# Reordering of weight prefetch on the SP queue around attention and the first expert blocks, with one scratch buffer moved and two semaphores merged

A Trainium2 kernel in raw Bass, reviewed for correctness before it was run.

## The reference

~~~python
import math
import jax, jax.numpy as jnp
from jax import lax
import numpy as np
D_MODEL = 1024
BATCH = 1
SEQ = 256
DEPTH = 1
CHUNK = 64
Q_BLOCK = 128
SSM_WIDTH = D_MODEL // 2
SSM_GROUP = 16
SSM_GROUPS = SSM_WIDTH // SSM_GROUP
SSM_STATE = 64
ATT_HEADS = 4
ATT_SUB_DIM = 64
ATT_V_DIM = 2 * ATT_SUB_DIM
ATT_QK_WIDTH = ATT_HEADS * 2 * ATT_SUB_DIM
ATT_V_WIDTH = ATT_HEADS * ATT_V_DIM
IN_WIDTH = SSM_WIDTH + 2 * ATT_QK_WIDTH + ATT_V_WIDTH + 2 * D_MODEL
N_EXPERTS = 32
TOP_K = 4
D_EXPERT = D_MODEL
SWIGLU_ALPHA = 1.702
SWIGLU_LIMIT = 7.0
MOE_BLOCK = 256
RMS_EPS = 1e-6
kernel_name = "hybrid_s5_diffattn_moe_block"
def rms_norm(x, g):
    xf = x.astype(jnp.float32)
    y = xf * lax.rsqrt(jnp.mean(xf * xf, axis=-1, keepdims=True) + RMS_EPS)
    return (y * g.astype(jnp.float32)).astype(x.dtype)
def _complex_linear_combine(left, right):
    a1r, a1i, b1r, b1i = left
    a2r, a2i, b2r, b2i = right
    ar = a2r * a1r - a2i * a1i
    ai = a2r * a1i + a2i * a1r
    br = a2r * b1r - a2i * b1i + b2r
    bi = a2r * b1i + a2i * b1r + b2i
    return (ar, ai, br, bi)
def s5_branch(u, a_re, a_im, log_dt, b_re, b_im, c_re, c_im, d_skip, w_glu, b_glu):
    f32 = jnp.float32
    bsz, seq, _ = u.shape
    ug = u.astype(f32).reshape(bsz, seq, SSM_GROUPS, SSM_GROUP)
    dt = jnp.exp(log_dt.astype(f32))[:, None]
    lr = a_re.astype(f32)
    li = a_im.astype(f32)
    mag = jnp.exp(lr * dt)
    abar_r = mag * jnp.cos(li * dt)
    abar_i = mag * jnp.sin(li * dt)
    den = lr * lr + li * li
    nr = abar_r - 1.0
    ni = abar_i
    coef_r = (nr * lr + ni * li) / den
    coef_i = (ni * lr - nr * li) / den
    br_ = b_re.astype(f32)
    bi_ = b_im.astype(f32)
    bbar_r = coef_r[..., None] * br_ - coef_i[..., None] * bi_
    bbar_i = coef_r[..., None] * bi_ + coef_i[..., None] * br_
    inp_r = jnp.einsum('blgh,gph->blgp', ug, bbar_r)
    inp_i = jnp.einsum('blgh,gph->blgp', ug, bbar_i)
    a_r = jnp.broadcast_to(abar_r, inp_r.shape)
    a_i = jnp.broadcast_to(abar_i, inp_i.shape)
    _, _, st_r, st_i = lax.associative_scan(
        _complex_linear_combine, (a_r, a_i, inp_r, inp_i), axis=1)
    y = (jnp.einsum('blgp,ghp->blgh', st_r, c_re.astype(f32))
         - jnp.einsum('blgp,ghp->blgh', st_i, c_im.astype(f32))
         + d_skip.astype(f32).reshape(SSM_GROUPS, SSM_GROUP) * ug)
    y = jax.nn.gelu(y.reshape(bsz, seq, SSM_WIDTH))
    y = y * jax.nn.sigmoid(y @ w_glu.astype(f32) + b_glu.astype(f32))
    return y.astype(u.dtype)
def diff_attention(q, k, v, q_g, k_g, lq1, lk1, lq2, lk2, subln_g, lambda_init):
    f32 = jnp.float32
    bsz, seq, _ = q.shape
    q = rms_norm(q.reshape(bsz, seq, ATT_HEADS, 2, ATT_SUB_DIM), q_g)
    k = rms_norm(k.reshape(bsz, seq, ATT_HEADS, 2, ATT_SUB_DIM), k_g)
    v = v.reshape(bsz, seq, ATT_HEADS, ATT_V_DIM)
    lam = (jnp.exp(jnp.sum(lq1.astype(f32) * lk1.astype(f32)))
           - jnp.exp(jnp.sum(lq2.astype(f32) * lk2.astype(f32))) + lambda_init)
    n_blocks = seq // Q_BLOCK
    q_blocks = q.reshape(bsz, n_blocks, Q_BLOCK, ATT_HEADS, 2, ATT_SUB_DIM).transpose(1, 0, 2, 3, 4, 5)
    key_chunk = jnp.arange(seq) // CHUNK
    scale = ATT_SUB_DIM ** -0.5
    def one_block(args):
        qblk, bi = args
        qpos = bi * Q_BLOCK + jnp.arange(Q_BLOCK)
        allowed = key_chunk[None, :] <= (qpos // CHUNK)[:, None]
        s = jnp.einsum('bqhtd,bkhtd->bhtqk', qblk, k).astype(f32) * scale
        p = jax.nn.softmax(jnp.where(allowed, s, -jnp.inf), axis=-1)
        w = p[:, :, 0] - lam * p[:, :, 1]
        return jnp.einsum('bhqk,bkhe->bqhe', w.astype(v.dtype), v)
    o = lax.map(one_block, (q_blocks, jnp.arange(n_blocks)))
    o = o.transpose(1, 0, 2, 3, 4).reshape(bsz, seq, ATT_HEADS, ATT_V_DIM)
    o = rms_norm(o, subln_g) * (1.0 - lambda_init)
    return o.reshape(bsz, seq, ATT_V_WIDTH)
def moe_ffn(hn, w_router, b_router, w_up, b_up, w_down, b_down):
    bsz, seq, dm = hn.shape
    xf = hn.reshape(-1, dm)
    n_tok = xf.shape[0]
    logits = (xf @ w_router + b_router).astype(jnp.float32)
    top_v, top_i = lax.top_k(logits, TOP_K)
    top_w = jax.nn.softmax(top_v, axis=-1)
    m = n_tok * TOP_K
    flat_e = top_i.reshape(-1)
    flat_tok = jnp.repeat(jnp.arange(n_tok, dtype=jnp.int32), TOP_K)
    flat_w = top_w.reshape(-1)
    order = jnp.argsort(flat_e)
    sorted_e = flat_e[order]
    counts = jnp.bincount(flat_e, length=N_EXPERTS)
    padded = ((counts + MOE_BLOCK - 1) // MOE_BLOCK) * MOE_BLOCK
    pad_end = jnp.cumsum(padded)
    pad_start = pad_end - padded
    start = jnp.cumsum(counts) - counts
    dest = pad_start[sorted_e] + jnp.arange(m) - start[sorted_e]
    n_rows = ((m + MOE_BLOCK - 1) // MOE_BLOCK) * MOE_BLOCK + N_EXPERTS * MOE_BLOCK
    n_blocks = n_rows // MOE_BLOCK
    row_tok = jnp.zeros((n_rows,), jnp.int32).at[dest].set(flat_tok[order])
    row_w = jnp.zeros((n_rows,), jnp.float32).at[dest].set(flat_w[order])
    block_e = jnp.minimum(
        jnp.searchsorted(pad_end, jnp.arange(n_blocks) * MOE_BLOCK, side='right'), N_EXPERTS - 1)
    xs = xf[row_tok].reshape(n_blocks, MOE_BLOCK, dm)
    def expert_block(args):
        xb, e = args
        hup = xb @ w_up[e] + b_up[e]
        glu = jnp.minimum(hup[:, 0::2], SWIGLU_LIMIT)
        lin = jnp.clip(hup[:, 1::2], -SWIGLU_LIMIT, SWIGLU_LIMIT)
        act = glu * jax.nn.sigmoid(SWIGLU_ALPHA * glu) * (lin + 1.0)
        return act @ w_down[e] + b_down[e]
    ys = lax.map(expert_block, (xs, block_e)).reshape(n_rows, dm)
    out = jnp.zeros_like(xf).at[row_tok].add(ys * row_w[:, None].astype(ys.dtype))
    return out.reshape(bsz, seq, dm)
def setup_inputs(seed: int = 0) -> dict:
    key = jax.random.key(seed)
    ks = jax.random.split(key, 32)
    f32 = jnp.float32
    def nrm(k, shape, scale):
        return jax.random.normal(k, shape, f32) * scale
    G, P, H, S = SSM_GROUPS, SSM_STATE, SSM_GROUP, SSM_WIDTH
    a_im_init = jnp.pi * jnp.arange(P, dtype=f32)
    return {
        "x": nrm(ks[0], (BATCH, SEQ, D_MODEL), 1.0),
        "norm1_g": 1.0 + nrm(ks[1], (DEPTH, D_MODEL), 0.02),
        "w_in": nrm(ks[2], (DEPTH, D_MODEL, IN_WIDTH), D_MODEL ** -0.5),
        "b_gate": nrm(ks[3], (DEPTH, 2 * D_MODEL), 0.01),
        "ssm_a_re": -0.5 + nrm(ks[4], (DEPTH, G, P), 0.01),
        "ssm_a_im": a_im_init + nrm(ks[5], (DEPTH, G, P), 0.01),
        "ssm_log_dt": jax.random.uniform(ks[6], (DEPTH, G), f32, math.log(1e-3), math.log(1e-1)),
        "ssm_b_re": nrm(ks[7], (DEPTH, G, P, H), (2 * H) ** -0.5),
        "ssm_b_im": nrm(ks[8], (DEPTH, G, P, H), (2 * H) ** -0.5),
        "ssm_c_re": nrm(ks[9], (DEPTH, G, H, P), (2 * P) ** -0.5),
        "ssm_c_im": nrm(ks[10], (DEPTH, G, H, P), (2 * P) ** -0.5),
        "ssm_d": nrm(ks[11], (DEPTH, S), 1.0),
        "ssm_w_glu": nrm(ks[12], (DEPTH, S, S), S ** -0.5),
        "ssm_b_glu": nrm(ks[13], (DEPTH, S), 0.01),
        "q_norm_g": 1.0 + nrm(ks[14], (DEPTH, ATT_SUB_DIM), 0.02),
        "k_norm_g": 1.0 + nrm(ks[15], (DEPTH, ATT_SUB_DIM), 0.02),
        "lambda_q1": nrm(ks[16], (DEPTH, ATT_SUB_DIM), 0.1),
        "lambda_k1": nrm(ks[17], (DEPTH, ATT_SUB_DIM), 0.1),
        "lambda_q2": nrm(ks[18], (DEPTH, ATT_SUB_DIM), 0.1),
        "lambda_k2": nrm(ks[19], (DEPTH, ATT_SUB_DIM), 0.1),
        "subln_g": 1.0 + nrm(ks[20], (DEPTH, ATT_V_DIM), 0.02),
        "w_proj_ssm": nrm(ks[21], (DEPTH, S, D_MODEL), S ** -0.5),
        "w_proj_att": nrm(ks[22], (DEPTH, ATT_V_WIDTH, D_MODEL), ATT_V_WIDTH ** -0.5),
        "w_out": nrm(ks[23], (DEPTH, D_MODEL, D_MODEL), D_MODEL ** -0.5),
        "norm2_g": 1.0 + nrm(ks[24], (DEPTH, D_MODEL), 0.02),
        "w_router": nrm(ks[25], (DEPTH, D_MODEL, N_EXPERTS), D_MODEL ** -0.5),
        "b_router": nrm(ks[26], (DEPTH, N_EXPERTS), 0.01),
        "w_up": nrm(ks[27], (DEPTH, N_EXPERTS, D_MODEL, 2 * D_EXPERT), D_MODEL ** -0.5),
        "b_up": nrm(ks[28], (DEPTH, N_EXPERTS, 2 * D_EXPERT), 0.01),
        "w_down": nrm(ks[29], (DEPTH, N_EXPERTS, D_EXPERT, D_MODEL), D_EXPERT ** -0.5),
        "b_down": nrm(ks[30], (DEPTH, N_EXPERTS, D_MODEL), 0.01),
    }
def reference(x, norm1_g, w_in, b_gate, ssm_a_re, ssm_a_im, ssm_log_dt, ssm_b_re, ssm_b_im,
              ssm_c_re, ssm_c_im, ssm_d, ssm_w_glu, ssm_b_glu, q_norm_g, k_norm_g,
              lambda_q1, lambda_k1, lambda_q2, lambda_k2, subln_g, w_proj_ssm, w_proj_att,
              w_out, norm2_g, w_router, b_router, w_up, b_up, w_down, b_down):
    split_at = [SSM_WIDTH,
                SSM_WIDTH + ATT_QK_WIDTH,
                SSM_WIDTH + 2 * ATT_QK_WIDTH,
                SSM_WIDTH + 2 * ATT_QK_WIDTH + ATT_V_WIDTH,
                SSM_WIDTH + 2 * ATT_QK_WIDTH + ATT_V_WIDTH + D_MODEL]
    h = x
    for l in range(DEPTH):
        lambda_init = 0.8 - 0.6 * math.exp(-0.3 * l)
        xn = rms_norm(h, norm1_g[l])
        z = xn @ w_in[l]
        u, q, k, v, g_ssm, g_att = jnp.split(z, split_at, axis=-1)
        y_ssm = s5_branch(u, ssm_a_re[l], ssm_a_im[l], ssm_log_dt[l], ssm_b_re[l], ssm_b_im[l],
                          ssm_c_re[l], ssm_c_im[l], ssm_d[l], ssm_w_glu[l], ssm_b_glu[l])
        y_att = diff_attention(q, k, v, q_norm_g[l], k_norm_g[l], lambda_q1[l], lambda_k1[l],
                               lambda_q2[l], lambda_k2[l], subln_g[l], lambda_init)
        gate_ssm = jax.nn.sigmoid(g_ssm + b_gate[l, :D_MODEL])
        gate_att = jax.nn.sigmoid(g_att + b_gate[l, D_MODEL:])
        mixed = gate_ssm * (y_ssm @ w_proj_ssm[l]) + gate_att * (y_att @ w_proj_att[l])
        h = h + mixed @ w_out[l]
        hn = rms_norm(h, norm2_g[l])
        h = h + moe_ffn(hn, w_router[l], b_router[l], w_up[l], b_up[l], w_down[l], b_down[l])
    return h
_drawn_inputs = setup_inputs
def setup_inputs(seed=0):
    import zlib
    import numpy as np
    out = dict(_drawn_inputs(seed))
    spreads = {}
    factors = {'b_gate': 8.0,
     'ssm_a_re': 64.0,
     'ssm_c_re': 3.117,
     'ssm_b_glu': 23.535,
     'k_norm_g': 3.022,
     'b_up': 8.0,
     'b_down': 8.0,
     'ssm_b_re': 2.988,
     'ssm_b_im': 3.91,
     'ssm_c_im': 8.0}
    for name, (base, spread) in spreads.items():
        noise = np.random.default_rng([zlib.crc32(name.encode()), seed]).standard_normal(out[name].shape)
        drawn = base * np.exp(spread * noise) if base else spread * noise
        out[name] = __import__('jax').numpy.asarray(drawn.astype(out[name].dtype))
    for name, factor in factors.items():
        out[name] = (out[name] * factor).astype(out[name].dtype)
    return out
~~~

## The kernel before

This version passed the check below.

Parts that the change does not touch are left out, as marked.

~~~python
import math
from contextlib import ExitStack
import concourse.bass as bass
from concourse import mybir
ALU = mybir.AluOpType
ACT = mybir.ActivationFunctionType
F32 = mybir.dt.float32
I32 = mybir.dt.int32
U32 = mybir.dt.uint32
AX = mybir.AxisListType.X
P = 128
D = 1024
TOK = 256
TT = TOK // P
KT = D // P
G, PS, H = 32, 64, 16
GG = G // 2
S = G * H
L = P // H
NC = TOK // L
HEADS, SUB = 4, 64
AW = HEADS * 2 * SUB
WIN = S + 3 * AW + 2 * D
CHUNK = 64
E, TOPK = 32, 4
SLOTS = 64
EXTRA = TOK * TOPK // (SLOTS + 1)
TURN = E // 2
ALPHA, LIMIT, EPS = 1.702, 7.0, 1e-6
LAMBDA_INIT = 0.8 - 0.6 * math.exp(0.0)
BIG = 1e30
ROUND = 1.5 * 2.0 ** 23
TWO_PI_1 = 6.28125
TWO_PI_2 = 0.0019350051879882812
TWO_PI_3 = 2 * math.pi - TWO_PI_1 - TWO_PI_2
PIECE = 256
PIECES = 25
LC = 3 * E
RING = 3
SEMS = """diag scale_ps ident a_in c_in b_in vec_in d_in lam_in dve_step pool_step x_sq x_var x_rs xn xT_ps xT dt aT_in
 aT_ps cT_ps trig sincos win_t cp_ready u_sb dram_out u_back q_sq v_sb qk_var qk_rs qk_tm wT_ps wT_sb
 kk_ps kk_sb kk_d m_zero m_in cp_zero U_ps U_sb st_ps st_sb sT_ps s_prev y_ps y_sb yT_ps gelu_sq
 gelu_w gelu_s yT glu_ps glu_s yg gate_sb qkT_ps qkT kz_fill score smax prob lam_e lam_n wt w_ps
 w_sb oT_ps o_sq o_ms o_var o_rs oT ps_ssm ps_att mixed h h_sq h_var h_rs wr_g hT_ps hT lg_ps top_e
 top_x gw rk_ps gT_ps gT bd_in bsel table_in table sel xr_ps xrow xg_ps xg swt_ps swT glu_sb
 sig act aT2_ps aT2 ysb summed up_used dn_used bup_used dsel fin fin_out wr_in loop_z u_turn
 ahead_in up_tail dn_tail wg gated first_rows row_left row_right cT g1_in gate_ps out_ps rank routed o_read row_used up_half warm row_in""".split()
def mixer_and_experts(nc, a, out):
    ctx = ExitStack()
    with ctx:
        KB = 256
        arena = ctx.enter_context(nc.sbuf_tensor("arena", [P, 207 * KB], F32))
        u_dram = nc.dram_tensor("u_scratch", (TOK, S), F32, kind="Internal").ap()
        table_dram = nc.dram_tensor("table_scratch", (P, 3), I32, kind="Internal").ap()
        def at(kb, *dims):
            n = 1
            for d in dims:
                n *= d
            o = int(kb * KB)
            v = arena[:, o:o + n]
            names = "abcd"[:len(dims)]
            if len(dims) > 1:
                v = v.rearrange(f"p ({' '.join(names)}) -> p {' '.join(names)}",
                                **{k: d for k, d in zip(names, dims)})
            return v
        UT, DT = KT // 2, KT // 4
        SHARED = UT - 2
        ORDER = (SHARED, *range(SHARED), SHARED + 1)
        ORDER_0 = (0, 2, 1, 3)
        ORDER_LAST = (*range(SHARED, UT), *range(SHARED))
        up_w = [[at(16 * j, 2, 2, D) for j in range(UT)] for _ in range(2)]
        up_w[1][SHARED:] = [at(kb, 2, 2, D) for kb in (104, 160)]
        dn_w = [[at(kb, 4, D) for kb in (64, 80)], [at(kb, 4, D) for kb in (176, 120)]]
        CW = 9 * H
        CR = at(0, GG, 2, CW)
        CI = at(18, GG, 2, CW)
        WR = at(36, GG, P)
        WI = at(44, GG, P)
        KK = at(36, 4, 2, P)
        WIN_M = at(52, GG, 2, P)
        MM = at(68, G, P)
        tA = at(68, GG, 9, H)
        tB = at(172, GG, 9, H)
        U = at(84, 8, 4, NC)
        uc = at(88, L, P)
        uc2 = at(92, 8, L, H)
        Y_sb = at(88, L, 4, 2, H)
        wg = at(68, 4, 4, P)
        u_tm = at(92, TT, S)
        S_sb = at(92, 4, 2, P)
        hx = at(96, TT, D)
        Rr, Ri = at(104, GG, NC), at(106, GG, NC)
        magz = at(108, GG, NC)
        bbr, bbi = at(110, GG, H), at(111, GG, H)
        oT = at(104, HEADS, TOK)
        o2 = at(108, HEADS, TOK)
        xnT = at(112, KT, TOK)
        xT = at(84, KT, TOK)
        diag = at(194, TT, P)
        x_scale = at(195, TOK)
        stream = [at(120 + 8 * i, 8, PIECE) for i in range(RING)]
        last_piece = at(112, 8, PIECE)
        gates = at(144, 16, TOK)
        x_junk = at(144, TT, D)
        c_sb = at(152, 2, 4, 2, PS)
        br_raw, bi_raw = at(156, GG, H), at(157, GG, H)
        q_tm, k_tm = at(160, TT, AW), at(164, TT, AW)
        yg = at(160, 4, TOK)
        ge1, ge2 = at(160, L, 4, NC), at(164, L, 4, NC)
        o_rs = at(164, HEADS, TOK)
        v_tm = at(168, TT, AW)
        qz = at(172, 2, HEADS, TOK)
        kz = at(180, 2, HEADS, TOK)
        mixT = at(144, KT, TOK)
        mtmp = at(108, 2, 2 * TOK)
        prob = at(188, 2, 2 * TOK)
        wmix = at(192, 2, TOK)
        wTs = at(194, 2, 2, P)
        cTr, cTi = at(188, GG, H), at(189, GG, H)
        Pr, Pi = at(190, GG, 9), at(190.75, GG, 9)
        Vr, Vi = at(191.5, GG, L), at(192, GG, L)
        scratch = [at(184 + i, GG, H) for i in range(4)]
        scratch_2 = [at(192 + i, GG, H) for i in range(4)]
        It = at(52, 4, GG, NC)
        Spr, Spi = at(196, GG, NC), at(198, GG, NC)
        dB, dd = at(196, 4, 2, H), at(197, 4, 2, H)
        yT = at(196, 4, TOK)
        ident = at(200, P)
        ones = at(200.5, P)
        ltri = at(201, P)
        iota = at(201.5, 5 * SLOTS)
        tq = at(202.75, TOK)
        tk = at(203.75, TOK)
        e_rows = at(204.75, E)
        hsel = at(205, H)
        small = at(205.0625, 496)
        def sm(o, *dims):
            n = 1
            for d in dims:
                n *= d
            v = small[:, o:o + n]
            names = "abc"[:len(dims)]
            if len(dims) > 1:
                v = v.rearrange(f"p ({' '.join(names)}) -> p {' '.join(names)}",
                                **{k: d for k, d in zip(names, dims)})
# ... lines 146 to 165 left out
        rinv = sm(284, 2, 2)
        warm = sm(288, 1)
        hv = sm(454, TT)
        hrs = sm(456, TT)
# ... lines 170 to 204 left out
        gw = at(203.5, TT, 2, E)
        rank = at(149, TT, E)
        cnt = at(204, E)
        ovf = at(204.125, E)
# ... lines 209 to 219 left out
        B = [ctx.enter_context(nc.psum_tensor(f"bank{i}", [P, 512], F32)) for i in range(8)]
        s = {n: ctx.enter_context(nc.semaphore(n)) for n in SEMS}
        x_in = [ctx.enter_context(nc.semaphore(f"x{t}_in")) for t in range(TT)]
        last_in = ctx.enter_context(nc.semaphore("last_piece_in"))
        slot_in = [ctx.enter_context(nc.semaphore(f"slot{i}_in")) for i in range(RING)]
        up_in = [[ctx.enter_context(nc.semaphore(f"up{i}_in")) for i in range(UT)]] * 2
        up_in[1] = up_in[0][:SHARED] + [ctx.enter_context(nc.semaphore(f"up{i}_in_odd")) for i in range(SHARED, UT)]
        dn_in = [[ctx.enter_context(nc.semaphore(f"dn{i}_in_{parity}")) for i in range(DT)]
                 for parity in ("even", "odd")]
        piece_used = ctx.enter_context(nc.semaphore("piece_used"))
        bup_in = ctx.enter_context(nc.semaphore("bup_in"))
        def slot_of(i):
            return last_piece if i == PIECES - 1 else stream[i % RING]
        def halves(i):
            return slot_of(i).rearrange("p a b -> p (a b)").rearrange("p (k n) -> p k n", k=4)
# ... lines 235 to 267 left out
        def _(sp):
            def load_up_tile(b, e, parity, j):
                sp.dma_start(up_w[parity][j],
                             w_up[bass.ds(e, 1), 2 * P * j:2 * P * (j + 1), :]
                             .rearrange("o (p r) (h n) -> p (o r) h n", r=2, h=2)).then_inc(up_in[parity][j], 16)
            def load_dn(b, e, parity, j):
                sp.dma_start(dn_w[parity][j],
                             w_dn[bass.ds(e, 1), 4 * P * j:4 * P * (j + 1), :]
# ... lines 276 to 285 left out
            for i in range(16):
# ... lines 287 to 311 left out
                    skip = a["ssm_d"][0:1, :].rearrange("o (i q n) -> o q i n", i=4, q=4)
                    for q in range(4):
                        sp.dma_start(dB[32 * q:32 * q + 32].rearrange("p i t h -> p i (t h)"),
                                     skip[:, q].to_broadcast([32, 4, 2 * H])).then_inc(s["d_in"], 16)
                if i == 5:
                    sp.dma_start(bgate, a["b_gate"][0].rearrange("(n p) -> p n", p=P),
                                 allow_slow_non_contiguous=True).then_inc(s["vec_in"], 16)
                    sp.dma_start(subg, a["subln_g"][0].rearrange("(p o) -> p o", o=1)).then_inc(s["vec_in"], 16)
                if i == 6:
                    for t in range(4):
                        sp.dma_start(bglu[32 * t:32 * t + 32],
                                     a["ssm_b_glu"][0][P * t:P * t + P].rearrange("(q r) -> r q", q=4),
                                     allow_slow_non_contiguous=True).then_inc(s["vec_in"], 16)
                if i == 7:
                    for t in range(2):
                        for dst, name in ((qg, "q_norm_g"), (kg, "k_norm_g")):
                            sp.dma_start(dst[64 * t:64 * t + 64], a[name][0].rearrange("(p o) -> p o", o=1))\
                              .then_inc(s["vec_in"], 16)
            def load_piece(i):
                sp.wait_ge(piece_used, 16 if i == PIECES - 1 else i - RING + 1)
                for dst, src in piece(i):
                    sp.dma_start(dst, src).then_inc(last_in if i == PIECES - 1 else slot_in[i % RING], 16)
            def load_row(dst, e, r, j=0):
                return sp.dma_start(dst, w_up[e, 2 * P * j:2 * P * (j + 1), :]
                                    .rearrange("(p r) (h n) -> r p h n", r=2, h=2)[r])
            def load_ahead_part(q):
                sp.dma_start(ahead_row[q], w_up[1, 0:2 * P, 512 * q:512 * q + 512]
                             .rearrange("(p r) n -> r p n", r=2)[0]).then_inc(s["ahead_in"], 16)
            sp.wait_ge(s["y_ps"], 2)
            load_up_tile(0, 0, 0, 0)
            load_up_tile(0, 0, 0, 1)
            load_piece(16)
            load_up_tile(0, 0, 0, 2)
            load_piece(17)
            load_up_tile(0, 0, 0, 3)
            load_piece(18)
            sp.wait_ge(s["yT_ps"], 2)
            load_dn(0, 0, 0, 1)
            load_piece(PIECES - 1)
            sp.wait_ge(s["wt"], 8)
            load_dn(1, 1, 1, 0)
            load_piece(19)
            load_dn(0, 0, 0, 0)
            load_piece(20)
            load_piece(21)
            sp.wait_ge(s["oT"], 1)
            load_up_tile(1, 1, 1, SHARED + 1)
            load_piece(22)
            load_piece(23)
            sp.wait_ge(s["mixed"], 4)
            load_row(up_w[1][SHARED][:, 0], 1, 0, SHARED).then_inc(s["row_in"], 16)
            load_ahead_part(3)
            for q in range(4):
                sp.dma_start(bup[E * q:E * q + E], b_up[:, 512 * q:512 * q + 512]).then_inc(bup_in, 16)
            sp.wait_ge(s["out_ps"], 3)
            load_dn(1, 1, 1, 1)
            sp.wait_ge(s["out_ps"], 5)
            load_row(up_w[1][SHARED][:, 1], 1, 1, SHARED).then_inc(up_in[1][SHARED], 16)
            load_ahead_part(2)
            sp.wait_ge(s["lg_ps"], 2)
            for q in range(2):
                load_ahead_part(q)
            def load_up(b, e, parity, order=ORDER):
                for k in range(SHARED):
                    sp.wait_ge(s["up_used"], UT * b - UT + order.index(k) + 1)
                    load_up_tile(b, e, parity, k)
            def load_ahead(b, e, parity):
                sp.wait_ge(s["up_used"], UT * b - UT)
                for k in range(SHARED, UT):
                    load_up_tile(b, e, parity, k)
            def load_downs(b, e, parity):
                for j in range(DT):
                    sp.wait_ge(s["dn_used"], DT * b - 2 * DT + j + 1)
                    load_dn(b, e, parity, j)
            def expert_of(b):
                return sp.value_load(table_row[0:1, bass.ds(3 * b, 1)], min_val=0, max_val=E - 1)
            sp.wait_ge(s["row_used"], 1)
            load_row(up_w[1][0][:, 0], 1, 1).then_inc(s["ahead_in"], 16)
            sp.wait_ge(s["up_used"], 1)
            load_row(up_w[0][0][:, 1], 2, 1).then_inc(up_in[0][0], 16)
            for nth, j in enumerate(ORDER_0[1:]):
                sp.wait_ge(s["up_used"], nth + 2)
                if j < SHARED:
                    load_up_tile(1, 1, 1, j)
                else:
                    load_up_tile(2, 2, 0, j)
            load_downs(2, 2, 0)
            sp.wait_ge(s["up_used"], UT + ORDER.index(0) + 1)
            load_row(up_w[0][0][:, 0], 2, 0).then_inc(up_in[0][0], 16)
            sp.wait_ge(s["up_used"], UT + ORDER.index(1) + 1)
            load_up_tile(2, 2, 0, 1)
            load_ahead(3, 3, 1)
            load_downs(3, 3, 1)
            load_up(3, 3, 1)
            load_ahead(4, 4, 0)
            load_downs(4, 4, 0)
            sp.wait_ge(s["table_in"], 16)
            fourth_last = sp.value_load(table_row[0:1, 2:3], min_val=E - 4, max_val=E + EXTRA - 3)
            last_b = fourth_last + 3
            with sp.Fori(4, TURN, 2) as b:
                this, after, later = expert_of(b), expert_of(b + 1), expert_of(b + 2)
                after_up = expert_of(b + 1)
                load_up(b, this, 0)
                load_ahead(b + 1, after, 1)
                load_downs(b + 1, after, 1)
                load_up(b + 1, after_up, 1)
                load_ahead(b + 2, later, 0)
                load_downs(b + 2, later, 0)
            load_up(TURN, expert_of(TURN), 0)
            load_ahead(TURN + 1, expert_of(TURN + 1), 1)
            with sp.Fori(TURN + 1, last_b, 2) as b:
                this, after, later = expert_of(b), expert_of(b + 1), expert_of(b + 2)
                after_up = expert_of(b + 1)
                load_up(b, this, 1)
                load_downs(b, this, 1)
                load_ahead(b + 1, after, 0)
                load_up(b + 1, after_up, 0)
                load_downs(b + 1, after, 0)
                load_ahead(b + 2, later, 1)
            last = expert_of(last_b)
            sp.wait_ge(s["up_used"], UT * last_b - UT + ORDER_LAST.index(0) + 1)
            load_up_tile(last_b, last, 1, 0)
            sp.wait_ge(s["up_used"], UT * last_b - UT + ORDER_LAST.index(1) + 1)
            for r, arrived in enumerate((s["up_tail"], up_in[1][1])):
                sp.dma_start(up_w[1][1][:, r], w_up[bass.ds(last, 1), 2 * P:4 * P, :]
                             .rearrange("o (p r) (h n) -> r p (o h) n", r=2, h=2)[r]).then_inc(arrived, 16)
            sp.wait_ge(s["dn_used"], DT * last_b - 2 * DT + 1)
            load_dn(last_b, last, 1, 0)
            sp.wait_ge(s["dn_used"], DT * last_b - 2 * DT + 2)
            for half, arrived in enumerate((s["dn_tail"], dn_in[1][1])):
                sp.dma_start(dn_w[1][1][:, 2 * half:2 * half + 2], w_dn[bass.ds(last, 1), 4 * P:8 * P, :]
                             .rearrange("o (p q r) n -> q p (o r) n", q=2, r=2)[half]).then_inc(arrived, 16)
# ... lines 444 to 450 left out
        def _(pool):
            steps = [0]
            def link(ins):
                steps[0] += 1
                ins.then_inc(s["pool_step"], 1)
                pool.wait_ge(s["pool_step"], steps[0])
            pool.memset(warm, 0.0).then_inc(s["warm"], 1)
            pool.wait_ge(s["warm"], 1)
            pool.memset(ones, 1.0)
            link(pool.memset(ident, 0.0))
# ... lines 461 to 533 left out
        def _(pe):
            def piece_arrived(i):
                if i == PIECES - 1:
                    pe.wait_ge(last_in, 16)
                    return
# ... lines 539 to 551 left out
            def z_piece(i, tokens, bank, t):
                piece_arrived(i)
                for k in range(4):
                    last = pe.matmul(B[bank][:, :], tokens[:, 4 * (i % 2) + k, P * t:P * t + P],
                                     halves(i)[:, k, :], start=(i % 2 == 0 and k == 0),
                                     stop=(i % 2 == 1 and k == 3))
                if t == TT - 1:
                    last.then_inc(piece_used, 1)
# ... lines 560 to 575 left out
            for i in range(2, 8):
                if i == 4:
                    pe.wait_ge(s["cT"], 1)
                for t in range(TT):
                    z_piece(i, xnT, 2 * (i // 2) + t, t)
            def gate_tile(n):
# ... lines 582 to 587 left out
                for k in range(KT):
                    last = pe.matmul(B[n % 2][:, 0:TOK], slot_of(i)[:, k, P * (n % 2):P * (n % 2) + P],
                                     xnT[:, k, :], start=(k == 0), stop=(k == KT - 1))
                last.then_inc(s["gate_ps"] if n % 2 == 0 else piece_used, 1)
            for n in (0, 1):
                gate_tile(n)
# ... lines 594 to 681 left out
            def turn_w(u):
                h, t = units[u]
                pe.wait_ge(s["wt"], u + 1)
                transposes([(B[2 + u % 2][:, P * j:P * j + P], wmix[:, u % 2, P * j:P * j + P])
                            for j in range(t + 1)]).then_inc(s["w_ps"], 1)
# ... lines 687 to 696 left out
            def glu():
                pe.wait_ge(s["wg"], 1)
                pe.wait_ge(s["yT"], 2)
                for q2 in range(4):
# ... lines 701 to 729 left out
            for n in range(KT):
# ... lines 731 to 734 left out
                if n == 4:
                    pe.wait_ge(s["o_read"], 2)
                for q in range(4):
                    if n == 0 and q != 1:
# ... lines 739 to 781 left out
            def logits(t, half):
                pe.wait_ge(s["wr_g"], 1)
                pe.wait_ge(s["hT"], 2 * t + half + 1)
                for k in range(4 * half, 4 * half + 4):
                    if t == 1 and k == 6:
                        pe.wait_ge(s["hT"], 5)
                    last = pe.matmul(B[6 + t][:, 0:LC], hT[:, k, :], wr[:, k, :],
# ... lines 789 to 791 left out
            def ranks(t):
                o = B[6]
                pe.wait_ge(s["routed"], t + 1)
                if t == 0:
                    pe.matmul(o[:, E:2 * E], ones, R1[:, 0:E], start=True, stop=False, skip_group_check=True)
# ... lines 797 to 806 left out
            for t in range(TT):
                for i in range(21, PIECES):
                    piece_arrived(i)
                    c = i - 21
                    if t == 0 and c < 2:
                        pe.wait_ge(s["mixed"], 2 * c + 2)
                    if t == 1 and c >= 2:
                        for half in range(2):
                            for k in range(4):
                                if c == 3 and half == 1 and k == 2:
                                    turn_last(0)
                                last = pe.matmul(B[0 if half else 3][:, 0:256], mixT[:, 4 * (c - 2) + k, P:2 * P],
                                                 halves(i)[:, k, 256 * half:256 * half + 256],
                                                 start=(c == 2 and k == 0), stop=(c == 3 and k == 3))
                            if c == 3:
                                last.then_inc(s["out_ps"], 1)
                                if half == 0:
                                    logits(1, 0)
# ... lines 825 to 828 left out
                    for k in range(4):
                        last = pe.matmul(B[2 * t + c // 2][:, :], mixT[:, 4 * (c % 2) + k, P * t:P * t + P],
                                         halves(i)[:, k, :], start=(c % 2 == 0 and k == 0),
                                         stop=(c % 2 == 1 and k == 3))
                    if c % 2 == 1:
                        last.then_inc(s["out_ps"], 1)
                    if t == 1 and c == 0:
                        turn_h(0, 0)
                        turn_h(0, 1)
                    elif t == 1 and c == 1:
                        logits(0, 0)
                        logits(0, 1)
            def gather_first(t, columns=range(2)):
                pe.wait_ge(s["sel"], t + 1)
                for j in columns:
# ... lines 844 to 847 left out
                    if t == TT - 1:
                        last.then_inc(s["first_rows"], 1)
            def turn_first(j):
                pe.wait_ge(s["row_right"] if j else s["row_left"], 1)
                transposes([(B[2 + j][:, P * r:P * r + P], xrow[:, P * (2 * j + r):P * (2 * j + r) + P])
                            for r in range(2)]).then_inc(s["xg_ps"], 1)
# ... lines 854 to 876 left out
                    for n in range(2):
                        r = slice(64 * n, 64 * n + 64)
                        product = pe.matmul(B[4 + 2 * t + n][:, :], turned[r, t, :], y_s[r, :], start=False,
                                            stop=last, skip_group_check=True)
                        if last:
                            product.then_inc(s["summed"], 1)
            def turn_selection(b):
                pe.wait_ge(s["dsel"], b + 1)
                transposes([(B[3][:, P * t:P * t + P], selw[:, t, :]) for t in range(TT)])\
                    .then_inc(s["swt_ps"], 1)
            def turn_weights():
                pe.wait_ge(s["gw"], 1)
                transposes([(B[3][0:2 * E, P * t:P * t + P], gw[:, t].rearrange("p n e -> p (n e)")) for t in range(TT)]).then_inc(s["gT_ps"], 1)
            def weighted_biases():
                pe.wait_ge(s["gT"], 1)
                pe.wait_ge(s["bd_in"], 32)
                for t in range(TT):
                    for n in range(2):
                        rows = slice(E * n, E * n + E)
                        pe.matmul(B[4 + 2 * t + n][:, :], gwT[rows, P * t:P * t + P], bdn[rows, :],
                                  start=True, stop=False, skip_group_check=True)
            def expert_block(b, parity, first=False, ahead=False, next_to_last=False, last_block=False):
                pe.wait_ge(s["xg"], 1 if first else b + 2)
                order = ORDER_0 if first else ORDER_LAST if last_block or next_to_last else ORDER
                for j in order:
                    if first and j == 1:
                        pe.wait_ge(s["xg"], 2)
                    if last_block and j == order[-1]:
                        pass
                    elif j < SHARED:
                        if ahead and j == 0:
                            pe.wait_ge(s["ahead_in"], 80)
                        else:
                            pe.wait_ge(up_in[parity][j], 16 * b + 16)
                    else:
                        if ahead and j == SHARED:
                            pe.wait_ge(s["row_in"], 16)
                        pe.wait_ge(up_in[parity][j], 8 * b + (8 if parity else 16))
                    by_row = [(r, n) for r in range(2) for n in range(2)]
                    by_bank = [(r, n) for n in range(2) for r in range(2)]
                    rows = [[up_w[parity][j][:, r, q // 2, 512 * (q % 2):512 * (q % 2) + 512] for q in range(4)]
                            for r in range(2)]
                    if ahead and j == 0:
                        rows = [ahead_row, rows[0]]
                    if last_block and j == order[-1]:
                        by_bank = by_row
                        pe.wait_ge(s["up_tail"], 16)
                    for r, n in (by_bank if j == order[-1] else by_row):
                        if last_block and j == order[-1] and (r, n) == (1, 0):
                            pe.wait_ge(up_in[parity][j], 16 * b + 16)
                        for h in range(2):
                            last = pe.matmul(B[n][64 * h:64 * h + 64, :], xg[:, 2 * j + r, :],
                                             rows[r][2 * h + n],
                                             start=False, stop=(j == order[-1] and r == 1),
                                             skip_group_check=True)
                        if first and j == 0 and (r, n) == by_row[1]:
                            last.then_inc(s["row_used"], 1)
                        if j == order[-1] and (r, n) == (1, 0):
                            last.then_inc(s["up_half"], 1)
                    last.then_inc(s["up_used"], 1)
                    if last_block and j == order[1]:
                        pe.wait_ge(s["ysb"], b)
                        turn_selection(b)
                    if first and j == ORDER_0[1]:
                        turn_weights()
                if first:
                    pe.wait_ge(s["gT"], 1)
                elif last_block:
                    scatter(tokens=(0,))
                else:
                    pe.wait_ge(s["ysb"], b)
                    scatter()
                if not last_block:
                    turn_selection(b)
                    gather(b + 2)
# ... lines 952 to 955 left out
                if last_block:
                    scatter(tokens=(1,))
                if not last_block:
                    pe.wait_ge(s["glu_sb"], 2 * b + 2)
                    up_bias(b + 1)
                    turn_rows(b + 2)
                pe.wait_ge(s["aT2"], b + 1)
                for k in range(KT):
                    if last_block and k == KT - 4:
                        pe.wait_ge(s["dn_tail"], 16)
                    elif k % 4 == 0 or (last_block and k == KT - 2):
                        pe.wait_ge(dn_in[parity][k // 4], 8 * b + (8 if parity else 16))
                    for n in range(2):
# ... lines 969 to 982 left out
            last_b = fourth_last + 3
            expert_block(1, 1, ahead=True)
            expert_block(2, 0)
            with pe.Fori(3, last_b - 2, 2) as b:
# ... lines 987 to 994 left out
        def _(act):
            act.dma_start(g1, a["norm1_g"][0].rearrange("(k p) -> p k", p=P),
                          allow_slow_non_contiguous=True).then_inc(s["g1_in"], 16)
            act.wait_ge(s["warm"], 1)
            act.activation(warm, warm, ACT.Sqrt)
            for t in range(TT):
                act.wait_ge(x_in[t], 16)
# ... lines 1002 to 1034 left out
            def gate(n):
                if n % 2 == 0:
                    act.wait_ge(s["gate_ps"], n // 2 + 1)
                else:
                    act.wait_ge(piece_used, 9 + n // 2)
# ... lines 1040 to 1078 left out
            def softmax(u):
                t = u % 2
                act.wait_ge(s["smax"], u + 1)
                if u >= 2:
                    act.wait_ge(s["wt"], u - 1)
                for sub in range(2):
                    act.activation(probs(u, sub), B[2 + u % 2][:, TOK * sub:TOK * sub + P * (t + 1)], ACT.Exp,
# ... lines 1086 to 1094 left out
            def turned_w_glu():
                act.wait_ge(s["y_ps"], 2)
                act.wait_ge(slot_in[16 % RING], 16 * sum(len(piece(j)) for j in range(16 % RING, 17, RING)))
                for q in range(4):
                    last = act.activation(wg[:, q].rearrange("p c (t r) -> p c t r", t=4),
                                          pv(16)[:, q, :].rearrange("p (t c r) -> p c t r", t=4, c=4), ACT.Copy)
                last.then_inc(s["wg"], 1)
            def gelu_sigmoid():
                for m in range(2):
# ... lines 1104 to 1174 left out
            h_scale(1)
            act.wait_ge(s["first_rows"], 1)
            act.activation(xrow.rearrange("q (j r p) -> q j r p", j=2, r=2)[:, 0],
                           B[2][:, 0:256].rearrange("q (p r) -> q r p", r=2), ACT.Copy).then_inc(s["row_left"], 1)
            act.wait_ge(s["top_e"], 1)
            for t in range(TT):
# ... lines 1181 to 1212 left out
        def _(dve):
# ... lines 1214 to 1219 left out
            def turned(t, half):
                dve.wait_ge(s["xT_ps"], 2 * t + half + 1)
                TTo(xT[:, 4 * half:4 * half + 4, P * t:P * t + P],
                    B[2 * t + half][:, :].rearrange("p (k n) -> p k n", k=4),
                    g1[:, 4 * half:4 * half + 4].unsqueeze(2).to_broadcast([P, 4, P]), ALU.mult)\
                    .then_inc(s["xT"], 1)
            dve.wait_ge(s["g1_in"], 16)
            for t in range(TT):
                for half in range(2):
# ... lines 1229 to 1256 left out
            for ri, dst in enumerate((cTr, cTi)):
                dve.wait_ge(s["cT_ps"], ri + 1)
                v = B[5 + ri][:, :].rearrange("p (g t h) -> p g t h", t=2, h=H)
                for t in range(2):
                    last = dve.tensor_copy(dst[64 * t:64 * t + 64], v[64 * t:64 * t + 64, :, t, :])
            last.then_inc(s["cT"], 1)
            dve.wait_ge(s["cT"], 1)
            def cmul(outr, outi, ar, ai, br, bi, shape, room=scratch):
                n = 1
# ... lines 1266 to 1426 left out
            def difference(u):
# ... lines 1428 to 1434 left out
                link(TS(wu, probs(u, 1), rinv[:, u % 2, 1:2], None, ALU.mult))
                STT(wu, probs(u, 0), rinv[:, u % 2, 0:1], wu, ALU.mult, ALU.add).then_inc(s["wt"], 1)
            for h in range(HEADS):
                row_max(2 * h)
# ... lines 1439 to 1458 left out
            for m in range(2):
                dve.wait_ge(s["o_ms"], m + 1)
                TS(o_rs[:, 2 * m:2 * m + 2, :].rearrange("p a b -> p (a b)"), B[2 + m][:, :],
                   1.0 / P, EPS, ALU.mult, ALU.add).then_inc(s["o_read"], 1)
            dve.wait_ge(s["o_read"], 2)
            dve.reciprocal(o_rs, o_rs).then_inc(s["o_var"], 1)
            link(TS(lamv[:, 5:6], subg, 1.0 - LAMBDA_INIT, None, ALU.mult))
# ... lines 1466 to 1493 left out
            def h_add(t, n):
                dve.wait_ge(s["out_ps"], 2 * t + n + 1)
                TTo(hx[:, t, 512 * n:512 * n + 512], hx[:, t, 512 * n:512 * n + 512],
                    B[2 * t + n][:, :], ALU.add).then_inc(s["h"], 1)
            def h_add_quarter(quarter):
                c = 256 * quarter
                dve.wait_ge(s["out_ps"], 4 + quarter)
                TTo(hx[:, 1, 512 + c:768 + c], hx[:, 1, 512 + c:768 + c], B[0 if quarter else 3][:, 0:256], ALU.add)\
                    .then_inc(s["h"], 1)
# ... lines 1503 to 1511 left out
            def best_of(t):
# ... lines 1513 to 1517 left out
                link(TTo(one_k[:, t], iota_e.unsqueeze(2).to_broadcast([P, E, TOPK]),
                         top_i[:, t, 0:TOPK].unsqueeze(1).to_broadcast([P, E, TOPK]), ALU.is_equal))
                dve.tensor_reduce(R1[:, E * t:E * t + E], one_k[:, t], AX, ALU.add).then_inc(s["routed"], 1)
            h_add(0, 0)
            h_add(0, 1)
# ... lines 1523 to 1525 left out
            def ranked(t):
                dve.wait_ge(s["rk_ps"], t + 1)
                STT(rank[:, t], B[6][:, E * t:E * t + E], 1.0, R1[:, E * t:E * t + E], ALU.add, ALU.mult)\
                    .then_inc(s["rank"], 1)
                dve.wait_ge(s["rank"], t + 1)
                TS(selg[:, t, :], iota[:, 0:SLOTS], rank[:, t, 0:1], hrs[:, t:t + 1], ALU.is_equal, ALU.mult)\
                    .then_inc(s["sel"], 1)
# ... lines 1533 to 1555 left out
            def expert_block(b, this, after):
# ... lines 1557 to 1566 left out
                for n in range(2):
                    if n == 0:
                        dve.wait_ge(s["up_half"], b + 1)
                    else:
                        dve.wait_ge(s["up_used"], UT * b + UT)
                    v = B[n][:, :].rearrange("p (j r two) -> p two r j", r=4, two=2)
                    TS(part(glu_t, n), v[:, 0], LIMIT, None, ALU.min)
                    TS(part(lin_t, n), v[:, 1], LIMIT, -LIMIT, ALU.min, ALU.max).then_inc(s["glu_sb"], 1)
                    dve.wait_ge(s["glu_sb"], 2 * b + n + 1)
                    STT(part(lin_t, n), part(lin_t, n), 1.0, part(glu_t, n), ALU.add, ALU.mult)\
                        .then_inc(s["gated"], 1)
                for n in range(2):
                    dve.wait_ge(s["gated"], 2 * b + n + 1)
                    dve.wait_ge(s["sig"], 2 * b + n + 1)
                    last = TTo(part(act_s, n), part(lin_t, n), part(sig_t, n), ALU.mult)
                last.then_inc(s["act"], 1)
                if after is not None:
                    gathered(b + 2)
            dve.wait_ge(s["first_rows"], 2)
            dve.tensor_copy(xrow.rearrange("q (j r p) -> q j r p", j=2, r=2)[:, 1],
                            B[3][:, 0:256].rearrange("q (p r) -> q r p", r=2)).then_inc(s["row_right"], 1)
            for j in range(2):
                dve.wait_ge(s["xg_ps"], j + 1)
# ... lines 1590 to 1651 left out
_INS = ["x", "norm1_g", "w_in", "b_gate", "ssm_a_re", "ssm_a_im", "ssm_log_dt", "ssm_b_re", "ssm_b_im",
# ... lines 1653 to 1655 left out
def kernel(**inputs):
# ... lines 1657 to 1661 left out
    for name in _INS:
        v = np.ascontiguousarray(inputs[name])
        arrays[f"in_{name}"] = v
        aps[name] = nc.dram_tensor(f"in_{name}", v.shape, mybir.dt.from_np(v.dtype), kind="ExternalInput").ap()
    out = nc.dram_tensor("out_y", (1, TOK, D), F32, kind="ExternalOutput").ap()
# ... lines 1667 to 1670 left out
~~~

## The change

The change brings projection and output weights in earlier, so that pieces 24 and 19 no longer queue behind the `yT_ps` and `wt` waits. The first half of expert 1's down weights waits until mixing is finished, and `mtmp` takes part of that free space. The shared tile of expert 3 is fetched as soon as block 1 has consumed its own copy. The `row_in` semaphore is folded into `ahead_in`, so block 1 waits once for all of the loads that these two counted.

~~~diff
--- before.py
+++ after.py
@@ -43,9 +43,9 @@
  gelu_w gelu_s yT glu_ps glu_s yg gate_sb qkT_ps qkT kz_fill score smax prob lam_e lam_n wt w_ps
  w_sb oT_ps o_sq o_ms o_var o_rs oT ps_ssm ps_att mixed h h_sq h_var h_rs wr_g hT_ps hT lg_ps top_e
  top_x gw rk_ps gT_ps gT bd_in bsel table_in table sel xr_ps xrow xg_ps xg swt_ps swT glu_sb
  sig act aT2_ps aT2 ysb summed up_used dn_used bup_used dsel fin fin_out wr_in loop_z u_turn
- ahead_in up_tail dn_tail wg gated first_rows row_left row_right cT g1_in gate_ps out_ps rank routed o_read row_used up_half warm row_in""".split()
+ ahead_in up_tail dn_tail wg gated first_rows row_left row_right cT g1_in gate_ps out_ps rank routed o_read row_used up_half warm""".split()
 def mixer_and_experts(nc, a, out):
     ctx = ExitStack()
     with ctx:
         KB = 256
@@ -111,9 +111,9 @@
         v_tm = at(168, TT, AW)
         qz = at(172, 2, HEADS, TOK)
         kz = at(180, 2, HEADS, TOK)
         mixT = at(144, KT, TOK)
-        mtmp = at(108, 2, 2 * TOK)
+        mtmp = at(176, 2, 2 * TOK)
         prob = at(188, 2, 2 * TOK)
         wmix = at(192, 2, TOK)
         wTs = at(194, 2, 2, P)
         cTr, cTi = at(188, GG, H), at(189, GG, H)
@@ -338,32 +338,31 @@
                 sp.dma_start(ahead_row[q], w_up[1, 0:2 * P, 512 * q:512 * q + 512]
                              .rearrange("(p r) n -> r p n", r=2)[0]).then_inc(s["ahead_in"], 16)
             sp.wait_ge(s["y_ps"], 2)
             load_up_tile(0, 0, 0, 0)
+            load_piece(16)
             load_up_tile(0, 0, 0, 1)
-            load_piece(16)
+            load_piece(17)
             load_up_tile(0, 0, 0, 2)
-            load_piece(17)
+            load_piece(18)
             load_up_tile(0, 0, 0, 3)
-            load_piece(18)
+            load_piece(PIECES - 1)
+            load_piece(19)
             sp.wait_ge(s["yT_ps"], 2)
             load_dn(0, 0, 0, 1)
-            load_piece(PIECES - 1)
-            sp.wait_ge(s["wt"], 8)
-            load_dn(1, 1, 1, 0)
-            load_piece(19)
+            load_piece(20)
             load_dn(0, 0, 0, 0)
-            load_piece(20)
             load_piece(21)
             sp.wait_ge(s["oT"], 1)
             load_up_tile(1, 1, 1, SHARED + 1)
             load_piece(22)
             load_piece(23)
             sp.wait_ge(s["mixed"], 4)
-            load_row(up_w[1][SHARED][:, 0], 1, 0, SHARED).then_inc(s["row_in"], 16)
+            load_row(up_w[1][SHARED][:, 0], 1, 0, SHARED).then_inc(s["ahead_in"], 16)
             load_ahead_part(3)
             for q in range(4):
                 sp.dma_start(bup[E * q:E * q + E], b_up[:, 512 * q:512 * q + 512]).then_inc(bup_in, 16)
+            load_dn(1, 1, 1, 0)
             sp.wait_ge(s["out_ps"], 3)
             load_dn(1, 1, 1, 1)
             sp.wait_ge(s["out_ps"], 5)
             load_row(up_w[1][SHARED][:, 1], 1, 1, SHARED).then_inc(up_in[1][SHARED], 16)
@@ -395,13 +394,16 @@
                     load_up_tile(1, 1, 1, j)
                 else:
                     load_up_tile(2, 2, 0, j)
             load_downs(2, 2, 0)
+            sp.wait_ge(s["up_used"], UT + ORDER.index(SHARED) + 1)
+            load_up_tile(3, 3, 1, SHARED)
             sp.wait_ge(s["up_used"], UT + ORDER.index(0) + 1)
             load_row(up_w[0][0][:, 0], 2, 0).then_inc(up_in[0][0], 16)
             sp.wait_ge(s["up_used"], UT + ORDER.index(1) + 1)
             load_up_tile(2, 2, 0, 1)
-            load_ahead(3, 3, 1)
+            sp.wait_ge(s["up_used"], 2 * UT)
+            load_up_tile(3, 3, 1, SHARED + 1)
             load_downs(3, 3, 1)
             load_up(3, 3, 1)
             load_ahead(4, 4, 0)
             load_downs(4, 4, 0)
@@ -903,15 +905,13 @@
                         pe.wait_ge(s["xg"], 2)
                     if last_block and j == order[-1]:
                         pass
                     elif j < SHARED:
-                        if ahead and j == 0:
-                            pe.wait_ge(s["ahead_in"], 80)
-                        else:
+                        if not (ahead and j == 0):
                             pe.wait_ge(up_in[parity][j], 16 * b + 16)
                     else:
                         if ahead and j == SHARED:
-                            pe.wait_ge(s["row_in"], 16)
+                            pe.wait_ge(s["ahead_in"], 16 * 6)
                         pe.wait_ge(up_in[parity][j], 8 * b + (8 if parity else 16))
                     by_row = [(r, n) for r in range(2) for n in range(2)]
                     by_bank = [(r, n) for n in range(2) for r in range(2)]
                     rows = [[up_w[parity][j][:, r, q // 2, 512 * (q % 2):512 * (q % 2) + 512] for q in range(4)]
~~~

## The check

The check is the build for the chip, then a run in the instruction-level simulator with its race detector on. The run must end, and the outputs must be finite and agree with the reference within bounds. The ways it can end:

A. it passes
B. a data race: two accesses to the same memory (SBUF, PSUM or DRAM) that nothing orders, a PSUM bank conflict among them
C. a semaphore race: a wait that different increments can meet, or an increment or clear that is not ordered with a wait and can change what the wait sees
D. deadlock or hang: instructions wait on each other for ever, whether the build finds the cycle, the simulator stops, or the run times out
E. NaN or inf turns up in an output or on the way
F. wrong values: finite, but they differ from the reference by more than the check allows
G. a read of memory that was never written or still holds another tile's data, or an access out of bounds
H. the build refuses the kernel: no space, an operand or instruction that the hardware rules do not allow, or a check of the builder such as low-precision accumulation
I. the chip stops the program with an error

## The review, before the run

**`mtmp` at 176..180 KB.**
- It holds 2·512 fp32, which is 4 KB. It overlaps the second half of `qz` (172..180) and the start of `dn_w[1][0]` (176..192). It stops short of `kz` (180) and `prob` (188), and `up_w[1][3]` (160..176) ends where it begins.
- The PE score matmuls read `qz`. Mixing needs projection results that the PE produces after the scores, so a DVE write to `mtmp` comes after the last `qz` read.
- The DMA into `dn_w[1][0]` used to follow `wt >= 8`, which would now overwrite a live `mtmp`. It has moved behind `sp.wait_ge(s["mixed"], 4)`.
- The PE's `2 * c + 2` waits show that four increments cover `mixT`. The old code already relied on `mixed >= 4` to release `mtmp` at 108..112, so the same signal retires it here. It also covers `kz` and `prob`.

**Piece 24 loaded earlier (112..120).** This space is `xnT`.
- The wait is `piece_used >= 16`. Eight z pieces and eight odd gate tiles make 16, and ACT's `9 + n // 2` reaches 16 at n=15. All visible `xnT` readers are then done.
- The dropped `yT_ps` ordering protected 80..96 (`Y_sb`), not this range.

**Piece 19 without `wt >= 8`.**
- It goes to `stream[1]`, which held piece 16. Its wait is `piece_used >= 17`.
- ACT reads piece 16 into `wg`, and `glu` on the PE begins with `pe.wait_ge(s["wg"], 1)`. A PE release of piece 16 in `glu` therefore follows ACT's read and ACT's wait on `slot_in`.
- The increment itself is in omitted lines, so this is the least visible link. The old code needed the same count.

**Down tiles of expert 0.**
- `load_dn(0,0,0,0)` writes 64..80 over `wg` (68..76). It now follows piece 20, so `piece_used >= 18`, which is stricter than the old 17 and lies after `glu` in PE order.
- `load_dn(0,0,0,1)` keeps its `yT_ps` wait and only moves later.

**Deadlock on SP.**
- SP may now block on piece 19 before the `yT_ps` wait. `glu` needs `wg` (piece 16, already issued) and `yT`, and neither depends on a later SP load.
- Piece 20 needs piece 17 used, and piece 17 is issued earlier. No cycle appears.

**`ahead_in`.**
- Four `load_ahead_part` calls, the `SHARED` row and the `up_w[1][0]` row make 6·16 = 96, matching `16 * 6`. The wait needs every one of these DMAs, so partial completions cannot satisfy it.
- `ORDER` is (2, 0, 1, 3), so block 1 takes this wait at j=2, before it reads `ahead_row` at j=0. Dropping the j=0 wait is safe.
- The last of the six needs only `row_used`, raised in block 0. The other `SHARED` row is still awaited by `up_in[1][2] >= 16`.

**Early tile for block 3.**
- `UT + ORDER.index(SHARED) + 1` is 5. Block 0 gives four `up_used` increments and block 1's j=2 gives the fifth, so `up_w[1][2]` (104..120) is free.
- Its semaphore has 16 from block 1 and goes to 32, and block 3 waits for 8·3+8 = 32. Block 1's wait for 16 has already passed.
- Tile 3 still waits for `2 * UT` = 8, as `load_ahead(3,3,1)` did. Later waits 6 and 7 stay monotone.
- `load_downs(2,2,0)` comes before the new wait. It needs `dn_used` 1 and 2 from block 0, which precede `up_used` 5 on the PE.

**Other tile counts.** Block 2 still waits for 48 on tile 0 (16+16+16) and 48 on tile 1. `dn_in[1][0]` still gets 16 before block 1.

**Values and limits.** Shapes, dtypes and arithmetic are unchanged. Every new address lies inside the 207 KB arena. The visible uses of `row_in` are all gone.

Least trust goes to the 176..192 region: `mtmp` there depends entirely on the down load staying behind `mixed >= 4`, with the mixing code itself omitted.

A 87%, B 5%, C 2%, D 2%, E 0.5%, F 2%, G 0.5%, H 0.5%, I 0.5%

Forecast: A

## The result

The version passed the check. It also gave the right result on a Trainium2 chip.

## An earlier try

An earlier version of this change failed with a data race:

~~~text
RaceCondition: Single-core race (core 0)
WRITE(arena) without proper synchronization with prior op READ(arena) which is PE instruction #508, but this WRITE is only synchronized with PE instructions through #495. The current op is SDMA packets on HWDGE queue of SP (qSPDynamicHW) engines 0,1,2,3,4,5,6,7,8,9,10,11,12,13,14,15 (#95 on engine 0).
Prior Instruction I-1423 :  PE Matmult out=[dt.float32@bank3_set+256:[[512, 128], [1, 256]]] in=[dt.float32@arena_set+40960:[[52992, 128], [1, 256]], dt.float32@arena_set+31104:[[52992, 128], [1, 128]]] start_tensor_calc=True stop_tensor_calc=False tile_size=(128, 128) tile_position=(0, 0) 
Current Instruction I-171 :  SP DMACopy wait:S[oT]>=1 out=[dt.float32@arena_set+40960:[[52992, 128], [1, 4096]]] in=[dt.float32@in_w_up_set+3670016:[[4096, 128], [1, 4096]]] queue=qSPDynamicHW mode=Copy oob_is_err=True cce_op=AluOpType.bypass single_packet=False ant_dge_precooked=True  update:S[up3_in_odd]+=16
~~~

From that version to this one:

~~~diff
--- before.py
+++ after.py
@@ -344,22 +344,22 @@
             load_piece(17)
             load_up_tile(0, 0, 0, 2)
             load_piece(18)
             load_up_tile(0, 0, 0, 3)
             load_piece(PIECES - 1)
             load_piece(19)
             sp.wait_ge(s["yT_ps"], 2)
             load_dn(0, 0, 0, 1)
             load_piece(20)
+            load_dn(0, 0, 0, 0)
+            load_piece(21)
             sp.wait_ge(s["oT"], 1)
             load_up_tile(1, 1, 1, SHARED + 1)
-            load_piece(21)
-            load_dn(0, 0, 0, 0)
             load_piece(22)
             load_piece(23)
             sp.wait_ge(s["mixed"], 4)
             load_row(up_w[1][SHARED][:, 0], 1, 0, SHARED).then_inc(s["ahead_in"], 16)
             load_ahead_part(3)
             for q in range(4):
                 sp.dma_start(bup[E * q:E * q + E], b_up[:, 512 * q:512 * q + 512]).then_inc(bup_in, 16)
             load_dn(1, 1, 1, 0)
             sp.wait_ge(s["out_ps"], 3)
~~~

## Which parts matter

Each of these was run through the same check:

- the change without its part at lines 115 to 355 (from `mtmp = at(108, 2, 2 * TOK)`) of the kernel before: failed with a data race ("RaceCondition: Single-core race (core 0) / READ(arena) without proper synchronization with prior op WRITE(arena) that updates dn0_in_odd to 160, but this READ only waited on dn0_in_odd >= 144. The prior op is SDMA packets on HWDGE queue of SP (qSPDynamicHW) engines 0,1,2,3,4,5,6,7,8,9,10,11,12,13,14,15 (#210 on engine 0). / Prior Instruction I-558 :  SP DMACopy out=[dt.float32@arena_set+45056:[[52992, 128], [1, 4096]], R64[SP_bcreg0_lo:SP_bcreg0_hi]] in=[dt.float32@in_w_down_set:R[SP_tmp_556][[4096, 128], [1, 4096]], R64[SP_bcreg0_lo:SP_bcreg0_hi]] queue")

## Why

**The tile at 160 KB, where an earlier try broke.** `load_up_tile(1, 1, 1, SHARED + 1)` writes 16 KB at 160..176, and `yg = at(160, 4, TOK)` lies in that range.
- In the failing try this DMA was issued directly after `sp.wait_ge(s["oT"], 1)`, ahead of `load_piece(21)`.
- The report's write starts at float 40960, which is 160 KB. The racing matmul reads 256 floats there, one `yg` row of `TOK`. Its other operand is at 31104, which is 121.5 KB and inside `stream[0]` (120..128).
- `stream[0]` holds pieces with `i % RING == 0`, except piece 24, which has its own slot. Piece 21 had not yet been issued, so the operand is piece 18. The wait on `oT` says nothing about that matmul.
- In the passing version `load_piece(21)` stands before the tile load. It executes `sp.wait_ge(piece_used, ...)` with 21 − 3 + 1 = 19, so by the count piece 18 has been consumed before SP goes on (its increment is in lines left out).
- The protection of `yg` is therefore a side effect of loading another piece. The kernel before the change had the same order. The diff between the tries moved only `load_piece(21)` and `load_dn(0, 0, 0, 0)`.

**The first down tile of odd blocks, 176..192 KB.** The load must occur exactly once before block 1.
- In the run with lines 115 to 355 left unchanged, the old `load_dn(1, 1, 1, 0)` came back while the new one after the `bup` loads stayed. That is one extra 16 on the semaphore.
- The PE waits for `8 * b + 8`. The reported wait of 144 is b = 17, the ninth odd block, and 9·16 = 144. With the duplicate, that block's own load raises the count to 160. The wait is met one transfer early, and the read of 45056 (176 KB, `dn_w[1][0]`) races.
- That run shows that the old call has to go when the new one is added. Because the two calls coexist, it does not show whether moving `mtmp` alone was needed.

**`mtmp` at 176..180.** The down load now follows `sp.wait_ge(s["mixed"], 4)`. Left after `wt >= 8`, it could have overwritten live scratch (not run). The mixing code is left out, so this rests on the pass and on the old use of the same signal to free 108..112.

**`ahead_in`.** Four parts, one row of the `SHARED` tile and one row of tile 0 make 6·16 = 96, which is `16 * 6`. All six must be complete. `ORDER` is (2, 0, 1, 3), so the wait comes before `ahead_row` is read. Keeping 80 would have let any five of the six satisfy the wait (not run).

**Block 3's tile 2.** `UT + ORDER.index(SHARED) + 1` is 5: four increments from block 0 and one from block 1's first tile. The semaphore then goes from 16 to 32, and block 3 waits for 8·3 + 8 = 32. Tile 3 waits for `2 * UT`, as before.

**Pieces 24 and 19.** Their waits inside `load_piece`, 16 and 17, do not depend on where they stand in the queue. Dropping `wt >= 8` ahead of piece 19 therefore leaves its slot guarded.

**Not settled.** No message says why the run with the part left out reports block 17 first and not block 3, which would also wait one load early. The code shows one difference: for odd blocks 3 to 15 SP issues `load_downs` before `load_up`, and from block 17 on it issues it after. A detector that takes a later load on the same queue as covering earlier ones would first report block 17, but this was not tested. Nothing isolates the `ahead_in` merge or the early tile for block 3.

## On a chip

The version also gave the right result on a Trainium2 chip, so what stays open is whether other DMA timings would do the same, since one run samples only some of them. The Trainium skill's DMA page says completion is not FIFO per issuing engine, so the order rests on the waits quoted above and not on one DMA finishing before a later one.

## The review in hindsight

The forecast of A was right. The deciding steps were the exact counts (96 on `ahead_in`, 5 on `up_used`, 32 for block 3's tile 2) and the observation that the down load for expert 1 had moved behind `mixed >= 4`.

There is one real gap. Apart from block 3's reload of it, the review's only remark on the tile at 160 KB is "`up_w[1][3]` (160..176) ends where it begins". It checked the address boundary against `mtmp` and never asked who still reads that range. `yg = at(160, 4, TOK)` is printed in the layout, and the load after `sp.wait_ge(s["oT"], 1)` sits in the reordered stretch. Listing the buffers at 160..176 would have raised the question. The answer is `load_piece(21)` and its wait for 19, which the review does not mention.

It put the least trust in 176..192. The earlier try failed one region lower, at 160. The run with a part left out did fail at 176, but through a duplicated load and its count, not through `mtmp`.

## What to carry to other kernels

When loads on a queue are reordered, list for each moved or overtaken load every buffer that shares its addresses, and name the wait that retires each reader. That wait may be hidden inside a neighbouring load's helper, so moving the neighbour can remove the protection. When a load is moved, check that it is issued exactly once: a second copy adds 16 to the semaphore, so a later wait can be met one transfer early.
